# A change to a kernel

A Trainium2 kernel in raw Bass. Each change is traced through the code before it is run; then its result is given, and at the end why.

## The inputs

From the reference program:

~~~python
D_MODEL = 1024
BATCH = 1
SEQ = 256
DEPTH = 2
HEAD_DIM = 64
D_MIX = D_MODEL
GROUP_W = D_MIX // 4
N_HEADS_A = GROUP_W // HEAD_DIM
N_HEADS_B = GROUP_W // HEAD_DIM
N_GROUPS_C = 4
N_GROUPS_D = 4
MOBA_BLOCK = 256
MOBA_TOPK = 3
QBLOCK = 128
ROPE_THETA = 500000.0
ROPE_DIM = HEAD_DIM // 4
SGU_CHUNK = 128
POOL_WINDOWS = (2, 4, 8, 16)
D_FF = 2816
CONV_WIDTH = 3
DN_ALPHA = (2 * DEPTH) ** 0.25
DN_BETA = (8 * DEPTH) ** -0.25
LN_EPS = 1e-5
IN_SIZES = (GROUP_W, GROUP_W, GROUP_W, GROUP_W, GROUP_W, GROUP_W, N_HEADS_B, GROUP_W, GROUP_W, GROUP_W)
IN_SPLITS = tuple(int(s) for s in np.cumsum(IN_SIZES)[:-1])
N_IN = int(sum(IN_SIZES))
CHUNK = 64
DN_HEADS = 8
DN_DK = 128
DN_DV = 128
DN_WIDTH = DN_HEADS * DN_DK
CONV_K = 4
SA_HEADS = 8
SA_HD = 128
SA_WIDTH = SA_HEADS * SA_HD
IDX_HEADS = 8
IDX_HD = 64
TOPK_MAX = 256
Q_BLOCK = 128
XA_HEADS = 4
XA_HD = 256
XA_WIDTH = XA_HEADS * XA_HD
N_MEM = 256
ROPE_DIV = 4
D_FF_2 = ((8 * D_MODEL // 3 + 255) // 256) * 256
def setup_inputs(seed=0):
    out = dict(first_inputs(seed))
    for name, value in second_inputs(seed + 1).items():
        if name != "x":
            out[name + "_2"] = value
    return out
def setup_inputs(seed=0):
    import zlib
    import numpy as np
    out = dict(_drawn_inputs(seed))
    spreads = {}
    factors = {'b_forget': 33.104,
     'sgu_ln_g': 3.576,
     'sgu_ln_b': 5.495,
     'norm_mem_2': 8.0,
     'dn_norm_2': 14.483,
     'norm_final_2': 8.074,
     'norm_ffn_2': 5.857}
    for name, (base, spread) in spreads.items():
        noise = np.random.default_rng([zlib.crc32(name.encode()), seed]).standard_normal(out[name].shape)
        drawn = base * np.exp(spread * noise) if base else spread * noise
        out[name] = __import__('jax').numpy.asarray(drawn.astype(out[name].dtype))
    for name, factor in factors.items():
        out[name] = (out[name] * factor).astype(out[name].dtype)
    return out
~~~

## The kernel

This version passes the check below. Parts that the changes do not touch are left out, as marked.

~~~python
from contextlib import ExitStack
import numpy as np
import concourse.bass as bass
from concourse import mybir
F32 = mybir.dt.float32
F32R = mybir.dt.float32r
I32 = mybir.dt.int32
ALU = mybir.AluOpType
ACT = mybir.ActivationFunctionType
AX_X = mybir.AxisListType.X
P = 128
T = 256
# ... lines 13 to 15 left out
DEPTH = 2
# ... lines 17 to 35 left out
    at, out = 0, {}
# ... lines 37 to 65 left out
    at = t[None, None, None, :]
# ... lines 67 to 102 left out
    def step(self, ins):
        self.n += 1
        ins.then_inc(self.sem, 1)
        self.eng.wait_ge(self.sem, self.n)
# ... lines 107 to 174 left out
    def up(self, name, *key, by=1):
        sem = self.handle(name)
        assert (name, *key) not in self.value, (name, key)
        self.count[BOTH_BLOCKS.get(name, name)] += by
        self.value[(name, *key)] = self.count[BOTH_BLOCKS.get(name, name)]
        return sem, by
    def at(self, name, *key):
        sem = self.handle(name)
        return sem, (self.known[(name, *key)] if self.known else 1)
class Area:
    def __init__(self, nc, start, end):
        self.nc, self.at, self.end = nc, start, end
# ... lines 187 to 207 left out
class Stream:
    def __init__(self, sig, raw, hi, lo, units):
        self.sig, self.raw, self.hi, self.lo, self.units = sig, raw, hi, lo, units
        self.sources, self.halves, self.ends, self.begun, self.hooks = [], [], {}, {}, {}
# ... lines 212 to 227 left out
    def send(self, sp, upto):
        sig = self.sig
        for n in range(self.sent, min(upto, len(self.sources))):
            source, count, last = self.sources[n]
            if n >= RAWS:
                sp.wait_ge(*sig.at("low", self.sources[n - RAWS][2]))
            sp.dma_start(self.raw[:, n % RAWS, 0:count * HW], source).then_inc(*sig.up(f"loaded{n % RAWS}", n, by=16))
            self.sent = n + 1
# ... lines 236 to 238 left out
        sig = self.sig
# ... lines 240 to 248 left out
        sig = self.sig
# ... lines 250 to 253 left out
    def act(self, act, pos):
        for q in range(self.at_act, pos // 2 + 1):
            for h in (range(HALVES) if q == 0 else (q + HALVES - 1,)):
                self.high(act, h)
            if q in self.ends and self.ends[q].act is not None:
                self.ends[q].act(act)
        self.at_act = max(self.at_act, pos // 2 + 1)
# ... lines 261 to 269 left out
    def dve(self, dve, pos):
        for q in range(self.at_dve, pos // 2 + 1):
            if q in self.ends and self.ends[q].dve is not None:
                self.ends[q].dve(dve)
            if ("dve", q) in self.hooks:
                self.hooks["dve", q](dve)
        self.at_dve = max(self.at_dve, pos // 2 + 1)
    def pe(self, pe, pos):
        sig = self.sig
# ... lines 279 to 316 left out
class Mixer1:
    def __init__(self, net, l):
        self.net, self.l = net, l
# ... lines 320 to 323 left out
        sig = net.sig
        def copied(name, dst, bank, unit):
            def act(act):
                act.wait_ge(*sig.at("product", unit().last))
                act.activation(dst, bank[:, :].rearrange("p (i t) -> p i t", i=2), ACT.Copy).then_inc(*sig.up("in_out", l, name))
# ... lines 329 to 349 left out
        def fm(name, bank, act, need=(), halves=2):
# ... lines 351 to 362 left out
        for n, (k, after) in enumerate(((4, "sgu"), (6, "pool"), (0, "A"), (2, "B"))):
# ... lines 364 to 371 left out
        self.units = [u[n] for n in ("gate", "cvdp", "cu", "aq", "ak", "bq", "bk", "abv", "o0", "o1", "o2", "o3")]
        self.groups = [("A", 0, self.aqk, 0, 0), ("A", 1, self.aqk, 0, 0), ("B", 0, self.bqk, 2, 256), ("B", 1, self.bqk, 2, 256)]
    def at(self, half):
        return 2 * (self.u["gate"].first + half)
    def pe(self, pe):
        net, l, sig = self.net, self.l, self.net.sig
        K, main, m = net.K, net.main, net.mem1
# ... lines 379 to 383 left out
        def scores(g):
            name, qt, qk, y0, v0 = self.groups[g]
            nk, q0 = (qt + 1) * P, qt * P
# ... lines 387 to 492 left out
    def act(self, act):
        net, l, sig = self.net, self.l, self.net.sig
        main, m = net.main, net.mem1
        def exponentials(g):
            name, qt, qk, y0, v0 = self.groups[g]
            nk = (qt + 1) * P
# ... lines 499 to 504 left out
        def turned_copy(g):
            name, qt, qk, y0, v0 = self.groups[g]
            n = 4 * (qt + 1)
            act.wait_ge(*sig.at("turned", l, g))
            act.activation(m["pt"][g][:, :, :], net.t1[g][:, 0:n * P].rearrange("p (n q) -> p n q", n=n), ACT.Copy
                           ).then_inc(*sig.up("turned_copy", l, g))
# ... lines 511 to 523 left out
        act.activation(lf[:, 2, :], lf[:, 1, :], ACT.Exp, scale=-1.0).then_inc(*sig.up("forget_exp", l))
# ... lines 525 to 530 left out
        act.wait_ge(*sig.at("banded", l))
# ... lines 532 to 537 left out
        for i in range(2):
            act.activation(net.ys[0][:, 6 + i, :], net.pool_bank[:, i * 256:(i + 1) * 256], ACT.Copy,
                           scale=net.prm(l, "pool_scale")[:, i:i + 1]).then_inc(*sig.up("y_high", l, "pool", i))
        main.act(act, self.at(13))
        high("sgu", 0, net.ys[0][:, 4:6, :], m["sgu"][:, :, :], ("sgu_done", l))
        main.act(act, self.at(14))
        exponentials(0)
# ... lines 545 to 553 stand in the diff
        main.act(act, self.at(20))
        weighted_high(0)
        turned_copy(2)
# ... lines 557 to 565 left out
        net, l, sig = self.net, self.l, self.net.sig
        main, m = net.main, net.mem1
# ... lines 568 to 573 left out
    def dve(self, dve):
        net, l, sig = self.net, self.l, self.net.sig
        K, main, m, prm = net.K, net.main, net.mem1, net.prm
        step = net.dve_chain.step
        lf = m["lf"]
        y, ab, lg = lf[:, 0, :], lf[:, 1, :], lf[:, 2, :]
        def weigh(g):
            name, qt, qk, y0, v0 = self.groups[g]
            nk = (qt + 1) * P
            sm = m["sm"][g][:, :, 0:nk]
            v = net.s1[g][:, 0:4 * nk].rearrange("p (h k) -> p h k", h=4)
            if name == "B":
                mask = m["forget"][:, qt, :, 0:nk]
            else:
                mask = K("causal").rearrange("p (q k) -> p q k", q=2)[:, qt:qt + 1, 0:nk].to_broadcast([P, 4, nk])
# ... lines 589 to 591 left out
            dve.tensor_tensor(sm, v, mask, ALU.add).then_inc(*sig.up("masked", l, g))
# ... lines 593 to 595 left out
        def normalise(g):
            name, qt, qk, y0, v0 = self.groups[g]
            nk = (qt + 1) * P
            sm = m["sm"][g][:, :, 0:nk]
            dve.wait_ge(*sig.at("exped", l, g))
            step(dve.reciprocal(m["rc"][:, g, :], m["sum"][:, g, :]))
            dve.tensor_tensor(sm, sm, m["rc"][:, g, :].unsqueeze(2).to_broadcast([P, 4, nk]), ALU.mult
                              ).then_inc(*sig.up("normed", l, g))
# ... lines 604 to 648 left out
        for i in range(2):
            dve.scalar_tensor_tensor(net.ys[1][:, 6 + i, :], net.pool_bank[:, i * 256:(i + 1) * 256],
                                     prm(l, "pool_scale")[:, i:i + 1], net.ys[0][:, 6 + i, :].bitcast(F32),
                                     ALU.mult, ALU.subtract).then_inc(*sig.up("y_low", l, "pool", 1 - i))
# ... lines 653 to 664 left out
        for i in range(2):
            dve.tensor_tensor(net.ys[1][:, 4 + i, :], m["sgu"][:, i, :], net.ys[0][:, 4 + i, :].bitcast(F32), ALU.subtract
# ... lines 667 to 676 stand in the diff
            c = slice(qt * P, (qt + 1) * P)
            dve.wait_ge(*sig.at("y_high", l, name, qt))
            dve.tensor_tensor(net.ys[1][:, y0:y0 + 2, c], net.o1[g % 2][:, 0:256].rearrange("p (i q) -> p i q", i=2),
                              net.ys[0][:, y0:y0 + 2, c].bitcast(F32), ALU.subtract).then_inc(*sig.up("y_low", l, name, qt))
        main.dve(dve, self.at(27))
class Feed1:
    def __init__(self, net, l):
        self.net, self.l = net, l
        sig, chunk, m = net.sig, net.chunk1, net.mem1
# ... lines 686 to 688 left out
        self.units = []
        ready = net.norm_ready("ln1", l)
        def conv_unit(n, i, val):
# ... lines 692 to 694 left out
            view = bank[:, :].rearrange("p (i t) -> p i t", i=2)
# ... lines 696 to 711 left out
            def act(act):
                act.wait_ge(*sig.at("product", u.last))
                if n >= 3:
                    act.wait_ge(*(sig.at("hid", l, (n - 3) // 2) if (n - 3) % 2 else sig.at("silu", l, (n - 3) // 2)))
                for j in range(2):
                    ins = act.activation(cb[:, j, :], view[:, j, :], ACT.Identity, scale=taps[:, 2, c0 + j:c0 + j + 1],
                                         bias=bias[:, c0 + j:c0 + j + 1])
                ins.then_inc(*sig.up("affine", l, n))
                if n:
                    late(act, n - 1)
                if n == 21:
                    late(act, n)
# ... lines 724 to 745 left out
            def dve(dve):
                dve.wait_ge(*sig.at("hid_high", l, i))
                dve.tensor_tensor(net.hs1[1][:, 2 * (i % 3):2 * (i % 3) + 2, :], m["hid"][:, i % 2, :, :],
                                   net.hs1[0][:, 2 * (i % 3):2 * (i % 3) + 2, :].bitcast(F32), ALU.subtract
                                   ).then_inc(*sig.up("hid_low", l, i))
# ... lines 751 to 766 left out
        net, l = self.net, self.l
# ... lines 768 to 772 left out
    def end(self):
# ... lines 774 to 783 stand in the diff
    def __init__(self, net, key, l, y, after, last):
        self.net, self.key, self.l, self.y, self.after, self.last = net, key, l, y, after, last
        self.tb = [net.bank[i] for i in range(4)]
        self.more = ("o" if key == "ln1" else "down", l)
    def end(self):
        return 2 * (self.after().last + 1)
    def pe(self, pe):
        net, sig, k_l = self.net, self.net.sig, (self.key, self.l)
# ... lines 792 to 803 left out
        net, sig, k_l = self.net, self.net.sig, (self.key, self.l)
# ... lines 805 to 818 left out
    def dve(self, dve):
        net, sig, k_l = self.net, self.net.sig, (self.key, self.l)
        step = net.dve_chain.step
        net.main.dve(dve, self.end())
        for tt in range(TT):
            for half in range(2):
                c = slice(half * HALF, (half + 1) * HALF)
                if tt == TT - 1 and half == 1:
                    dve.wait_ge(*sig.at("product", self.after().last))
                else:
                    dve.wait_ge(*sig.at("summed", self.more, tt, half))
# ... lines 830 to 836 left out
        for tt in range(TT):
# ... lines 838 to 840 left out
            for half in range(2):
# ... lines 842 to 852 left out
                ins.then_inc(*sig.up("x_final", 2 * tt + half))
        if self.last:
            dve.wait_ge(*sig.at("x_final", 3))
# ... lines 856 to 866 left out
    def pool(self, pool):
        net, sig, k_l = self.net, self.net.sig, (self.key, self.l)
# ... lines 869 to 873 left out
        for tt in range(TT):
            for half in range(2):
                c = slice(half * HALF, (half + 1) * HALF)
                net.main.pool(pool, self.end() + 2 * (4 if self.key == "ln1" else 2) * (2 * tt + half))
                pool.wait_ge(*sig.at("xn", *k_l, tt, half))
                net.pool_chain.step(pool.tensor_tensor(net.xtok[:, tt, c], net.xn[:, tt, c], rows[:, 0, c], ALU.mult))
                pool.tensor_tensor(net.xtok[:, tt, c], net.xtok[:, tt, c], rows[:, 1, c], ALU.add
# ... lines 881 to 886 stand in the diff
            sp.dma_start(net.ln_rows[self.key][:, :, :], net.ln_dram(1, self.key)).then_inc(
                *sig.up("ln_rows_" + self.key, 1, by=16))
# ... lines 889 to 899 left out
class Norm2:
    def __init__(self, net, key, l, after=None, more=None):
        self.net, self.key, self.l, self.after, self.more = net, key, l, after, more
        self.tb = [net.bank[i] for i in range(4)]
        self.gain = net.prm2(l, key)
    def end(self):
        return 2 * (self.after().last + 1)
    def pe(self, pe):
        net, sig, k_l = self.net, self.net.sig, (self.key, self.l)
# ... lines 909 to 918 left out
    def act(self, act):
        net, sig, k_l = self.net, self.net.sig, (self.key, self.l)
# ... lines 921 to 927 left out
        for i in range(4):
            act.wait_ge(*sig.at("turned_x", *k_l, i))
            for j in range(2):
                k = 2 * i + j
                ins = act.activation(net.xs[0][:, k, :], self.tb[i][:, j * T:(j + 1) * T], ACT.Copy,
                                     scale=self.gain[:, k:k + 1])
            ins.then_inc(*sig.up("x_turned_high", *k_l, i))
    def dve(self, dve):
        net, sig, k_l = self.net, self.net.sig, (self.key, self.l)
        step = net.dve_chain.step
        if self.after is not None:
            net.main.dve(dve, self.end())
        for tt in range(TT):
            for half in range(2):
                c = slice(half * HALF, (half + 1) * HALF)
                if self.after is not None:
                    if tt == TT - 1 and half == 1:
                        dve.wait_ge(*sig.at("product", self.after().last))
# ... lines 946 to 971 left out
    def sp(self, sp):
        return
class Final:
    def __init__(self, net, after, more):
        self.net, self.after, self.more = net, after, more
    def end(self):
        return 2 * (self.after().last + 1)
# ... lines 979 to 981 left out
        net, sig, main = self.net, self.net.sig, self.net.main
# ... lines 983 to 996 left out
        net, sig = self.net, self.net.sig
        step = net.dve_chain.step
# ... lines 999 to 1022 left out
    def sp(self, sp):
        net, sig = self.net, self.net.sig
        net.main.send(sp, len(net.main.sources))
        sp.wait_ge(*sig.at("turned_x", "norm_ffn", DEPTH - 1, 3))
        sp.dma_start(net.mem2["gain"][:, :], net.a["norm_final"].to_broadcast([P, D])).then_inc(*sig.up("gain_loaded", by=16))
        for tt in range(TT):
            for half in range(2):
                c = slice(half * HALF, (half + 1) * HALF)
                sp.wait_ge(*sig.at("finished", tt, half))
                sp.dma_start(net.out[tt * P:(tt + 1) * P, c], net.xn2[:, tt, c]).then_inc(*sig.up("stored", tt, half, by=16))
        sp.wait_ge(*sig.at("stored", 1, 1))
class Feed2:
    def __init__(self, net, l):
        self.net, self.l = net, l
        sig, chunk, m = net.sig, net.chunk2, net.mem2
        ready = net.norm_ready("norm_ffn", l)
        self.units, self.down = [], []
# ... lines 1040 to 1052 left out
            def act(act):
                act.wait_ge(*sig.at("product", u.last))
                if i >= 2:
                    act.wait_ge(*sig.at("hid", "second", l, i - 2))
                act.activation(m["gates"][:, i % 2, :, :], bank[:, :].rearrange("p (i t) -> p i t", i=2), ACT.Silu
                               ).then_inc(*sig.up("silu", "second", l, i))
                if i:
                    high(act, i - 1)
            def dve(dve):
                if i:
                    low(dve, i - 1)
# ... lines 1064 to 1068 left out
            def act(act):
                if i == 10:
                    high(act, i)
            def dve(dve):
                dve.wait_ge(*sig.at("product", u.last))
                dve.wait_ge(*sig.at("silu", "second", l, i))
                if i >= 2:
                    dve.wait_ge(*sig.at("hid_low", "second", l, i - 2))
                dve.tensor_tensor(m["hid"][:, i % 2, :, :], m["gates"][:, i % 2, :, :],
                                  bank[:, :].rearrange("p (i t) -> p i t", i=2), ALU.mult).then_inc(*sig.up("hid", "second", l, i))
                if i == 10:
                    low(dve, i)
# ... lines 1081 to 1090 left out
        net, l = self.net, self.l
# ... lines 1092 to 1095 left out
    def end(self):
        return 2 * (self.units[-1].last + 1)
    def pe(self, pe):
        self.net.main.pe(pe, self.end())
    def act(self, act):
        self.net.main.act(act, self.end() - (2 * HALVES if self.l == DEPTH - 1 else 0))
    def dve(self, dve):
        self.net.main.dve(dve, self.end())
    def pool(self, pool):
        self.net.main.pool(pool, self.end())
class Mixer2:
    def __init__(self, net, l):
        self.net, self.l = net, l
        sig, chunk, m = net.sig, net.chunk2, net.mem2
        xs, bank = net.xs, net.bank
# ... lines 1111 to 1114 left out
        def add(name, layout, x, banks_used, release, act=None, dve=None, parts=None, **more):
# ... lines 1116 to 1145 left out
            def act(act):
                act.wait_ge(*sig.at("product", u[name].last))
                if c >= 2:
                    act.wait_ge(*sig.at("silu2", l, c - 2))
                for j in range(2):
                    ins = act.activation(cb[:, j, :], two(b)[:, j, :], ACT.Copy, scale=taps[:, 3, c0 + j:c0 + j + 1])
                ins.then_inc(*sig.up("affine2", l, c))
                if before is not None:
                    silu(act, before)
            def dve(dve):
                dve.wait_ge(*sig.at("affine2", l, c))
                for tap in (1, 2, 3):
                    for j in range(2):
                        ins = dve.scalar_tensor_tensor(cb[:, j, tap:T], two(b)[:, j, 0:T - tap], taps[:, 3 - tap, c0 + j:c0 + j + 1],
                                                       cb[:, j, tap:T], ALU.mult, ALU.add)
                    if tap < 3:
                        net.dve_chain.step(ins)
                ins.then_inc(*sig.up("tapped2", l, c))
# ... lines 1164 to 1168 left out
            def act(act):
                act.wait_ge(*sig.at("product", u[name].last))
                act.activation(dst, two(b), ACT.Silu).then_inc(*sig.up("in_out2", l, name))
                if before is not None:
                    silu(act, before)
            add(name, "features", xs, [b], ("in_out2", l, name), act=act)
        b, before = 5, None
        for hf in range(2):
# ... lines 1177 to 1184 left out
            def act(act):
                act.wait_ge(*sig.at("product", u[name].last))
                act.activation(dst, two(b), ACT.Copy).then_inc(*sig.up("in_out2", l, name))
# ... lines 1188 to 1191 left out
            def act(act):
                act.wait_ge(*sig.at("product", u[name].last))
                for tt in range(TT):
                    ins = act.activation(dst[:, tt, :], bank[bs[tt]][:, :], ACT.Copy)
                ins.then_inc(*sig.up("in_out2", l, name))
# ... lines 1197 to 1237 left out
            def act(act):
                if k == 2 and n == 3:
                    merged_high(act, 3)
            def dve(dve):
                acc, gate = m["acc"][:, 2 * n:2 * n + 2, :], m["gate"][:, n % 2, :, :]
                dve.wait_ge(*sig.at("product", u[name].last))
                dve.wait_ge(*sig.at("gated", l, k, n))
                if k == 0:
                    dve.scalar_tensor_tensor(acc, gate, 1.0, two(b), ALU.add, ALU.mult).then_inc(*sig.up("merged", l, k, n))
                else:
                    net.dve_chain.step(dve.scalar_tensor_tensor(gate, gate, 1.0, two(b), ALU.add, ALU.mult))
                    dve.tensor_tensor(acc, acc, gate, ALU.add).then_inc(*sig.up("merged", l, k, n))
                if k == 2 and n:
                    merged_low(dve, n - 1)
                if k == 2 and n == 3:
                    merged_low(dve, 3)
# ... lines 1254 to 1277 left out
        for n in range(4):
            self.order.append(f"out{n}")
            u[f"out{n}"] = Unit([(chunk(l, f"out{n}"), 2)], (2 * n, n == 3), [v[:, 2 * n:2 * n + 2, :] for v in m["ms"]],
# ... lines 1281 to 1299 stand in the diff
        for name, gap in gaps:
            at += gap
            out[name] = at
        return out
    def at(self, half):
        return 2 * (self.u["sm"].first + half)
    def step_at(self, hf, name):
        return self.at(0) + self.steps[hf][name]
    def rope_hooks(self, name, dst, j, perm, cos, sin):
        net, l, sig, m = self.net, self.l, self.net.sig, self.net.mem2
# ... lines 1310 to 1316 left out
        def dve(dve):
            self.turn_pair(dve, dst, j, rot[:, :].rearrange("p (i t) -> p i t", i=2), cos, sin)
        self.u[name].hooks = {("pe", 2): pe, ("dve", 3): dve}
    def turn_pair(self, dve, raw, j, rot, cos, sin):
        net, l, sig, m = self.net, self.l, self.net.sig, self.net.mem2
# ... lines 1322 to 1326 left out
        dve.tensor_tensor(r, rot, sin.unsqueeze(1).to_broadcast([P, w, T]), ALU.mult).then_inc(*sig.up("rot_read", l, j))
# ... lines 1328 to 1331 left out
        net, l, sig = self.net, self.l, self.net.sig
        K, main, m, bank = net.K, net.main, net.mem2, net.bank
# ... lines 1334 to 1357 left out
        for hf in range(2):
# ... lines 1359 to 1405 left out
        net, l, sig = self.net, self.l, self.net.sig
        K, main, m, bank = net.K, net.main, net.mem2, net.bank
# ... lines 1408 to 1467 left out
    def solve_pe(self, pe, hf):
        net, l, sig = self.net, self.l, self.net.sig
        K, main, m, bank = net.K, net.main, net.mem2, net.bank
        h = m["half"]
        yd, cp = bank[0:2], bank[2:4]
        both = [slice(c * CH, (c + 1) * CH) for c in range(2)]
# ... lines 1474 to 1480 left out
        for lv in range(1, 6):
# ... lines 1482 to 1501 left out
        for g in range(2):
# ... lines 1503 to 1506 left out
            mm.then_inc(*sig.up("solved", l, hf, g))
# ... lines 1508 to 1512 left out
        net, l, sig = self.net, self.l, self.net.sig
        K, main, m, bank = net.K, net.main, net.mem2, net.bank
# ... lines 1515 to 1554 left out
    def index_pe(self, pe, qt, half):
        net, l, sig, m = self.net, self.l, self.net.sig, self.net.mem2
        nk = (qt + 1) * P
        net.main.pe(pe, self.at(half))
        if qt == 0:
            pe.wait_ge(*sig.at("roped2", l, 10))
# ... lines 1561 to 1566 stand in the diff
                           m["ik"][r, 0:nk], start=True, stop=True)
        mm.then_inc(*sig.up("index_scored", l, qt))
    def scores_pe(self, pe, g):
        net, l, sig, m = self.net, self.l, self.net.sig, self.net.mem2
        qt, h0 = g // 2, 4 * (g % 2)
        nk = (qt + 1) * P
# ... lines 1573 to 1578 stand in the diff
        mm.then_inc(*sig.up("scored2", l, g))
    def turn_pe(self, pe, g):
        net, l, sig, m = self.net, self.l, self.net.sig, self.net.mem2
# ... lines 1582 to 1589 left out
        net, l, sig, m = self.net, self.l, self.net.sig, self.net.mem2
        qt, h0 = g // 2, 4 * (g % 2)
# ... lines 1592 to 1600 left out
        net, l, sig, m = self.net, self.l, self.net.sig, self.net.mem2
# ... lines 1602 to 1609 left out
        net, l, sig, m = self.net, self.l, self.net.sig, self.net.mem2
# ... lines 1611 to 1617 left out
        net, l, sig, m = self.net, self.l, self.net.sig, self.net.mem2
# ... lines 1619 to 1628 left out
    def act(self, act):
        net, l, sig = self.net, self.l, self.net.sig
        K, main, m, bank = net.K, net.main, net.mem2, net.bank
        def key_log(hf, j, b):
            act.wait_ge(*sig.at("key_sum", l, hf, j))
            act.activation(m["keys"][:, j, :, :], bank[b][:, :].rearrange("p (i t) -> p i t", i=2), ACT.Ln, bias=K("eps")
                           ).then_inc(*sig.up("key_logged", l, hf, j))
# ... lines 1636 to 1645 stand in the diff
        act.activation(m["beta"][:, :], m["small"][:, 0, :], ACT.Exp, scale=-1.0).then_inc(*sig.up("beta_exp", l))
        act.activation(m["ea"][:, :], net.prm2(l, "a_log")[0:8, :], ACT.Exp).then_inc(*sig.up("alog", l))
        act.wait_ge(*sig.at("absed2", l))
        act.activation(m["lf2"][:, :], m["ab2"][:, :], ACT.Exp, scale=-1.0).then_inc(*sig.up("decay_exp", l))
# ... lines 1650 to 1653 left out
        act.activation(m["rowq"][:, 3, :], m["ab2"][:, :], ACT.Exp, scale=-1.0).then_inc(*sig.up("ged", l))
# ... lines 1655 to 1658 left out
        for hf in range(2):
# ... lines 1660 to 1710 left out
    def chain_act(self, act, hf, key_log):
        net, l, sig = self.net, self.l, self.net.sig
        K, main, m, bank = net.K, net.main, net.mem2, net.bank
# ... lines 1714 to 1742 left out
        for tt in range(TT):
# ... lines 1744 to 1748 left out
            act.activation(m["o_ms"][:, pr], m["o_ms"][:, pr], ACT.Exp, scale=-0.5).then_inc(*sig.up("o_root", l, hf, tt))
# ... lines 1750 to 1754 left out
    def index_act(self, act, qt):
        net, l, sig, m = self.net, self.l, self.net.sig, self.net.mem2
        nk = (qt + 1) * P
        act.wait_ge(*sig.at("index_scored", l, qt))
        if qt:
            act.wait_ge(*sig.at("index_summed", l, 0))
# ... lines 1761 to 1764 left out
    def exponentials(self, act, g):
        net, l, sig, m = self.net, self.l, self.net.sig, self.net.mem2
        act.wait_ge(*sig.at("shifted2", l, g))
        nk = m["sm"][g].shape[2]
        for h in range(4):
            src = m["sm"][g][:, h, :] if g < 4 else net.dense[g - 4][:, h * T:(h + 1) * T]
            ins = act.activation(m["sm"][g][:, h, :], src, ACT.Exp, bias=m["mx2"][:, g, h:h + 1],
                                 scale=P ** -0.5 if g < 4 else T ** -0.5, accum_out=m["sum2"][:, g, h:h + 1])
        ins.then_inc(*sig.up("exped2", l, g))
    def turned_copy(self, act, g):
        net, l, sig, m = self.net, self.l, self.net.sig, self.net.mem2
        n = m["pt"][g].shape[1]
        src = net.sparse[g] if g < 4 else net.dense[g - 4]
        act.wait_ge(*sig.at("turned2", l, g))
        act.activation(m["pt"][g][:, :, :], src[:, 0:n * P].rearrange("p (n q) -> p n q", n=n), ACT.Copy
                       ).then_inc(*sig.up("turned_copy2", l, g))
    def attended(self, g):
        net, m = self.net, self.net.mem2
# ... lines 1783 to 1789 left out
        l, sig = self.l, self.net.sig
        src, pair, key = self.attended(g)
        act.wait_ge(*sig.at("weighted2", l, g))
        act.activation(pair[0], src, ACT.Copy).then_inc(*sig.up("o_high", l, *key))
    def weighted_low(self, dve, g):
        l, sig = self.l, self.net.sig
        src, pair, key = self.attended(g)
        dve.wait_ge(*sig.at("o_high", l, *key))
        dve.tensor_tensor(pair[1], src, pair[0].bitcast(F32), ALU.subtract).then_inc(*sig.up("o_low", l, *key))
    def pool(self, pool):
        self.net.main.pool(pool, 2 * (self.units[-1].last + 1))
    def dve(self, dve):
# ... lines 1802 to 1809 stand in the diff
        dve.wait_ge(*sig.at("in_out2", l, "sm"))
# ... lines 1811 to 1826 left out
        dve.tensor_tensor(ab.rearrange("p (c i) -> p c i", c=NCH), v, v[:, :, CH - 1:CH].to_broadcast([8, NCH, CH]),
                          ALU.subtract).then_inc(*sig.up("gced", l))
# ... lines 1829 to 1834 left out
        dve.tensor_copy(m["tokq"][:, :, :, :], bank[3][:, 0:TT * QTY * 8].rearrange("p (t q h) -> p t q h", t=TT, q=QTY)
                        ).then_inc(*sig.up("token_rows", l))
# ... lines 1837 to 1842 left out
        for hf in range(2):
# ... lines 1844 to 1892 left out
        self.normalise(dve, 4)
        self.normalise(dve, 5)
        main.dve(dve, self.at(104))
        self.weighted_low(dve, 4)
# ... lines 1897 to 1923 stand in the diff
        step, h, tokq = net.dve_chain.step, m["half"], m["tokq"]
# ... lines 1925 to 1928 left out
        main.dve(dve, self.step_at(hf, "spread"))
# ... lines 1930 to 1965 left out
            dve.tensor_tensor(h["at"][:, pr, :], squares(tt), h["e"][:, pr, :], ALU.mult).then_inc(*sig.up("at_made", l, hf, tt))
# ... lines 1967 to 1971 left out
        for tt in range(TT):
# ... lines 1973 to 1979 left out
            dve.tensor_tensor(h["ti"][:, pr, :], K("eye").unsqueeze(1).to_broadcast([P, 4, CH]), h["ti"][:, pr, :],
                              ALU.subtract).then_inc(*sig.up("begun", l, hf, tt))
    def solve_dve(self, dve, hf):
        net, l, sig = self.net, self.l, self.net.sig
        K, main, m, bank = net.K, net.main, net.mem2, net.bank
        step, h = net.dve_chain.step, m["half"]
        lev = K("levels").rearrange("p (l i) -> p l i", l=6)
        def four(b):
# ... lines 1988 to 2000 stand in the diff
                dve.wait_ge(*(sig.at("kept", l, hf, g, lv - 1) if lv > 1 else sig.at("t_begun", l, hf, g)))
                ins = dve.tensor_tensor(h["ti"][:, pr, :], h["ti"][:, pr, :], four(2 + g), ALU.subtract)
# ... lines 2003 to 2010 stand in the diff
    def scan_dve(self, dve, hf, unit_key):
        net, l, sig = self.net, self.l, self.net.sig
        K, main, m, bank = net.K, net.main, net.mem2, net.bank
        step, h = net.dve_chain.step, m["half"]
# ... lines 2015 to 2028 stand in the diff
                if c:
                    dve.wait_ge(*sig.at("o_done", l, hf, c - 1))
                for hh in range(4):
                    at = (c + 1) * CH - 1
# ... lines 2033 to 2038 stand in the diff
            pr = slice(4 * tt, 4 * tt + 4)
# ... lines 2040 to 2052 left out
        for tt in range(TT):
            c = slice(tt * P, (tt + 1) * P)
            hi, lo = (w[:, 4 * hf:4 * hf + 4, c] for w in m["o"][0])
            dve.wait_ge(*sig.at("o_high", l, 0, hf, tt))
            dve.tensor_tensor(lo, h["ot"][:, tt, :, :], hi.bitcast(F32), ALU.subtract).then_inc(*sig.up("o_low", l, 0, hf, tt))
# ... lines 2058 to 2069 stand in the diff
        dve.wait_ge(*sig.at("index_summed", l, qt))
    def index_mask(self, dve, qt, between):
        net, l, sig, m = self.net, self.l, self.net.sig, self.net.mem2
        step, nk = net.dve_chain.step, (qt + 1) * P
        sc, wk = m["sc"][:, 0:nk], m["wk"][:, 0:nk]
# ... lines 2075 to 2081 left out
        step(dve.tensor_scalar(m["mask"][:, qt, 0:nk], wk, -NEG, None, ALU.mult))
    def weigh(self, dve, g):
        net, l, sig, m = self.net, self.l, self.net.sig, self.net.mem2
        step = net.dve_chain.step
        sm, mx = m["sm"][g], m["mx2"][:, g, :]
        nk = sm.shape[2]
# ... lines 2088 to 2090 left out
            step(dve.tensor_tensor(sm, src, m["mask"][:, g // 2:g // 2 + 1, 0:nk].to_broadcast([P, 4, nk]), ALU.add))
# ... lines 2092 to 2095 left out
    def normalise(self, dve, g):
        net, l, sig, m = self.net, self.l, self.net.sig, self.net.mem2
        sm = m["sm"][g]
        dve.wait_ge(*sig.at("exped2", l, g))
        net.dve_chain.step(dve.reciprocal(m["rc2"][:, g, :], m["sum2"][:, g, :]))
        dve.tensor_tensor(sm, sm, m["rc2"][:, g, :].unsqueeze(2).to_broadcast([P, 4, sm.shape[2]]), ALU.mult
                          ).then_inc(*sig.up("normed2", l, g))
class Net:
    def __init__(self, nc, ctx, a, out, known):
        self.nc, self.a, self.out = nc, a, out
        self.sig = sig = Signals(nc, ctx, known)
# ... lines 2107 to 2115 left out
        self.bank = [banks(nc, f"bank{i}", i) for i in range(8)]
# ... lines 2117 to 2119 left out
        self.dve_chain, self.pool_chain = (Chain(None, sig.handle(n)) for n in ("dve_step", "pool_step"))
# ... lines 2121 to 2139 left out
    def K(self, name):
        c = CC[name]
        return self.const[:, c] if c.stop <= NCC2 else self.more[:, c.start - NCC2:c.stop - NCC2]
# ... lines 2143 to 2186 left out
    def second_memory(self, area):
        nc = self.nc
        self.mem2 = m = {}
        self.tables = area.take("tables", [P, 4, T])
        start = area.at
        def place(name, at, shape, dt=F32):
            return Area(nc, start + 1024 * at, SBUF_END).take(name, shape, dt)
# ... lines 2194 to 2201 stand in the diff
            h[n] = place(n, 32 + 4 * i, [P, NP, CH if n in SQUARES else P])[:, :, :]
            if other in SQUARES:
                h[other] = h[n]
            elif other:
                h[other] = place(other, 32 + 4 * i, [P, NP, P])[:, :, :]
# ... lines 2207 to 2236 left out
        m["tokq"] = rest.take("tokq", [P, TT, QTY, 8])
        m["half_bias"], m["m8"] = rest.take("half_bias", [P, 24]), rest.take("m8", [P, 8])
        m["mx2"], m["sum2"], m["rc2"] = (rest.take(n, [P, 6, 4]) for n in ("mx2", "sum2", "rc2"))
        m["o_ms"] = rest.take("o_ms", [P, NP])
# ... lines 2241 to 2246 stand in the diff
        return self.par[:, l, PC1[name]]
# ... lines 2248 to 2269 left out
    def run(self):
        nc, sig, a, main, const = self.nc, self.sig, self.a, self.main, self.const
        xT = self.xn[:, :, :].rearrange("p t (k c) -> p (t k) c", c=T)
        with nc.Block() as block:
            @block.sync
            def _(sp):
                sp.dma_start(xT, a["xT"]).then_inc(*sig.up("x_loaded", by=16))
                main.send(sp, 3)
                sp.dma_start(self.par[:, 0, :], a["par1"][0]).then_inc(*sig.up("par_loaded", 0, by=16))
                sp.dma_start(const[:, 0:NCC0], a["const"][:, 0:NCC0]).then_inc(*sig.up("const_loaded", by=16))
                main.send(sp, 5)
                sp.dma_start(self.more[:, :], a["const"][:, NCC2:NCC]).then_inc(*sig.up("more_loaded", by=16))
                sp.dma_start(self.mem1["rows"][:, :, :], a["rows1"].rearrange("(o l) n -> o l n", o=1).to_broadcast([P, DEPTH, 512])
                             ).then_inc(*sig.up("rows_loaded", by=16))
                main.send(sp, 7)
                sp.dma_start(self.xtok[:, :, :], a["x"].rearrange("(t p) d -> p t d", p=P)).then_inc(*sig.up("x_tok_loaded", by=16))
                main.send(sp, 9)
                for key in ("ln1", "ln2"):
                    sp.dma_start(self.ln_rows[key][:, :, :], self.ln_dram(0, key)).then_inc(*sig.up("ln_rows_" + key, 0, by=16))
                sp.dma_start(self.par[:, 1, :], a["par1"][1]).then_inc(*sig.up("par_loaded", 1, by=16))
# ... lines 2290 to 2296 stand in the diff
                for s in self.stages:
# ... lines 2298 to 2387 left out
~~~

## The check

Each version is built for the chip and then run in the instruction-level simulator with its race detector on. The run must end, and the outputs must be finite and agree with the reference within bounds. A version can fail by a data race, a semaphore race, a deadlock, NaN or inf, wrong values, a read of memory that it has not written, or a refusal by the build. The simulator fills memory that was never written with NaN and refuses most reads of bytes that still belong to an earlier tile.

## Change 1, to the kernel above

~~~diff
--- before.py
+++ after.py
@@ -545,9 +545,9 @@
         main.act(act, self.at(16))
         exponentials(1)
         main.act(act, self.at(17))
+        turned_copy(0)
+        main.act(act, self.at(18))
         exponentials(2)
-        main.act(act, self.at(18))
-        turned_copy(0)
         main.act(act, self.at(19))
         turned_copy(1)
         exponentials(3)
@@ -667,10 +667,10 @@
                               ).then_inc(*sig.up("y_low", l, "sgu", i))
         weigh(1)
         normalise(0)
+        normalise(1)
         weigh(2)
-        normalise(1)
+        normalise(2)
         weigh(3)
-        normalise(2)
         normalise(3)
         for g in range(4):
             name, qt, qk, y0, v0 = self.groups[g]
@@ -774,10 +774,49 @@
         return 2 * (self.units[-1].last + 1)
     def pe(self, pe):
         self.net.main.pe(pe, self.end())
+    def after_unit(self, n):
+        return 2 * (self.units[n].last + 1)
+    def sp(self, sp):
+        net, sig, m = self.net, self.net.sig, self.net.mem2
+        return
     def act(self, act):
-        self.net.main.act(act, self.end())
+        net, sig, m, main = self.net, self.net.sig, self.net.mem2, self.net.main
+        if self.l == DEPTH - 1:
+            main.act(act, self.after_unit(16))
+            act.wait_ge(*sig.at("reduced"))
+            act.activation(net.tables[:, 2:4, :], m["angle"][:, :, :], ACT.Sin).then_inc(*sig.up("sined", 0))
+            act.activation(m["half_sine"][:, :, :], m["angle"][:, :, :], ACT.Sin, scale=0.5).then_inc(*sig.up("sined", 1))
+        main.act(act, self.end())
     def dve(self, dve):
-        self.net.main.dve(dve, self.end())
+        net, sig, m, main = self.net, self.net.sig, self.net.mem2, self.net.main
+        if self.l == DEPTH - 1:
+            step = net.dve_chain.step
+            magic = 1.5 * 2.0 ** 23
+            c1 = 6.28125
+            c2 = float((np.float32(2 * np.pi - c1).view(np.int32) // 4096 * 4096).astype(np.int32).view(np.float32))
+            c3 = 2 * np.pi - c1 - c2
+            pos, a, k, h = m["pos"][:, :], m["angle"][:, :, :], m["turns"][:, :, :], m["half_sine"][:, :, :]
+            main.dve(dve, self.after_unit(4))
+            dve.wait_ge(*sig.at("pos_loaded"))
+            step(dve.tensor_copy(pos, m["turns"][:, 0, :].bitcast(I32)))
+            for j in range(2):
+                ins = dve.tensor_scalar(a[:, j, :], pos, net.K("freq")[:, j:j + 1], None, ALU.mult)
+            step(ins)
+            main.dve(dve, self.after_unit(7))
+            step(dve.tensor_scalar(k, a, 1.0 / (2 * np.pi), magic, ALU.mult, ALU.add))
+            step(dve.tensor_scalar(k, k, magic, None, ALU.subtract))
+            main.dve(dve, self.after_unit(10))
+            for c in (c1, c2):
+                step(dve.scalar_tensor_tensor(a, k, -c, a, ALU.mult, ALU.add))
+            main.dve(dve, self.after_unit(13))
+            step(dve.scalar_tensor_tensor(a, k, -c3, a, ALU.mult, ALU.add))
+            dve.tensor_scalar(a, a, 3.1415925, -3.1415925, ALU.min, ALU.max).then_inc(*sig.up("reduced"))
+            main.dve(dve, self.after_unit(19))
+            dve.wait_ge(*sig.at("sined", 1))
+            step(dve.tensor_tensor(h, h, h, ALU.mult))
+            main.dve(dve, self.after_unit(22))
+            step(dve.tensor_scalar(net.tables[:, 0:2, :], h, -2.0, 1.0, ALU.mult, ALU.add))
+        main.dve(dve, self.end())
     def pool(self, pool):
         self.net.main.pool(pool, self.end())
 class Norm1:
@@ -881,6 +920,11 @@
                                    ).then_inc(*sig.up("x_tok", *k_l, 2 * tt + half))
     def sp(self, sp):
         net, sig = self.net, self.net.sig
+        if self.key == "ln1" and self.l == DEPTH - 1:
+            net.main.send(sp, net.main.halves[self.after().last][0] + 1)
+            sp.wait_ge(*sig.at("banded", self.l))
+            sp.dma_start(net.mem2["turns"][:, 0, :].bitcast(I32), net.a["positions"].to_broadcast([P, T])
+                         ).then_inc(*sig.up("pos_loaded", by=16))
         net.main.send(sp, net.main.halves[self.after().last][0] + 1 + (5 if self.last else 12 if self.key == "ln1" else 9))
         if self.l == 0:
             sp.wait_ge(*sig.at("x_tok", self.key, 0, 3))
@@ -1281,19 +1325,15 @@
                                 [net.y[:, tt * D:(tt + 1) * D] for tt in range(TT)], [("merged_low", l, n)], more=("out", l))
         u["out0"].need = u["out0"].need + [("gated", l, 1, 3), ("merged", l, 1, 3)]
         self.units = [u[n] for n in self.order]
-        self.steps = [self.places(0, 32), self.places(1, 76)]
+        self.steps = [self.places(0, 32), self.places(1, 79)]
     def sp(self, sp):
         net, l, sig, m = self.net, self.l, self.net.sig, self.net.mem2
-        if l == 0:
-            sp.wait_ge(*sig.at("x_final", 3))
-            sp.dma_start(m["turns"][:, 0, :].bitcast(I32), net.a["positions"].to_broadcast([P, T])
-                         ).then_inc(*sig.up("pos_loaded", by=16))
         net.main.send(sp, net.main.halves[self.u["sm"].first + 76][0])
         sp.wait_ge(*sig.at("scored2", l, 3))
         sp.dma_start(m["mem"], net.a["mem"].rearrange("(t p) d -> p t d", p=P)).then_inc(*sig.up("mem_loaded", l, by=16))
     def places(self, hf, start):
         gaps = ([("spread", 0), ("spread_e", 2 if hf == 0 else 1), ("k0", 2 if hf == 0 else 1), ("k1", 1), ("v0", 1), ("v1", 1), ("q0", 1), ("q1", 1), ("beta", 1),
-                 ("g0", 1), ("g1", 1), ("lower0", 2), ("lower1", 1)] + [(f"{n}{lv}", 1) for lv in range(1, 6) for n in ("y", "c")]
+                 ("g0", 1), ("g1", 1), ("lower0", 2), ("lower1", 1)] + [(f"{n}{lv}", 2 if hf == 0 and f"{n}{lv}" in ("c1", "y3", "c4") else 1) for lv in range(1, 6) for n in ("y", "c")]
                 + [("solved", 1)] + [(f"{n}{c}", g) for c in range(NCH) for n, g in (("w", 2), ("o", 1))]
                 + [("tail0", 4), ("tail1", 1)])
         at, out = start, {}
@@ -1561,6 +1601,7 @@
             pe.wait_ge(*sig.at("o_dn", l, 1, 1))
         else:
             pe.wait_ge(*sig.at("in_out2", l, "sv1"))
+            pe.wait_ge(*sig.at("index_summed", l, 0))
         for h in range(8):
             r = slice((h % 2) * 64, (h % 2 + 1) * 64)
             mm = pe.matmul(net.index[qt][h % 2][:, (h // 2) * nk:(h // 2 + 1) * nk], m["iq"][r, h // 2, qt * P:(qt + 1) * P],
@@ -1573,6 +1614,8 @@
         pe.wait_ge(*sig.at("relued", l, qt))
         if g == 0:
             pe.wait_ge(*sig.at("roped2", l, 8))
+        if g == 3:
+            pe.wait_ge(*sig.at("index_summed", l, 1))
         for h in range(4):
             mm = pe.matmul(net.sparse[g][:, h * nk:(h + 1) * nk], m["sq"][:, h0 + h, qt * P:(qt + 1) * P], m["sk"][:, h0 + h, 0:nk],
                            start=True, stop=True)
@@ -1636,10 +1679,6 @@
             act.wait_ge(*sig.at("key_logged", l, hf, j))
             act.activation(m["keys"][:, j, :, :], m["keys"][:, j, :, :], ACT.Exp, scale=-0.5
                            ).then_inc(*sig.up("key_inverse", l, hf, j))
-        if l == 0:
-            act.wait_ge(*sig.at("reduced"))
-            act.activation(net.tables[:, 2:4, :], m["angle"][:, :, :], ACT.Sin).then_inc(*sig.up("sined", 0))
-            act.activation(m["half_sine"][:, :, :], m["angle"][:, :, :], ACT.Sin, scale=0.5).then_inc(*sig.up("sined", 1))
         main.act(act, self.at(2))
         act.preload_act_table_set("natural_log_exp_and_others")
         act.wait_ge(*sig.at("in_out2", l, "sm"))
@@ -1802,8 +1841,6 @@
         net, l, sig = self.net, self.l, self.net.sig
         K, main, m, bank = net.K, net.main, net.mem2, net.bank
         step, prm = net.dve_chain.step, net.prm2
-        if l == 0:
-            self.angles(dve)
         dve.tensor_scalar(m["half_bias"][:, :], prm(l, "b_gate"), 0.5, None, ALU.mult).then_inc(*sig.up("half_bias", l))
         y, ab, lf, small, rowq = m["y2"][:, :], m["ab2"][:, :], m["lf2"][:, :], m["small"], m["rowq"]
         dve.memset(m["on2"][:, :], 1.0).then_inc(*sig.up("ones_set2", l))
@@ -1897,27 +1934,6 @@
         main.dve(dve, self.at(105))
         self.weighted_low(dve, 5)
         main.dve(dve, 2 * (self.units[-1].last + 1))
-    def angles(self, dve):
-        net, sig, m = self.net, self.net.sig, self.net.mem2
-        K, step = net.K, net.dve_chain.step
-        magic = 1.5 * 2.0 ** 23
-        c1 = 6.28125
-        c2 = float((np.float32(2 * np.pi - c1).view(np.int32) // 4096 * 4096).astype(np.int32).view(np.float32))
-        c3 = 2 * np.pi - c1 - c2
-        pos, a, k, h = m["pos"][:, :], m["angle"][:, :, :], m["turns"][:, :, :], m["half_sine"][:, :, :]
-        dve.wait_ge(*sig.at("pos_loaded"))
-        step(dve.tensor_copy(pos, m["turns"][:, 0, :].bitcast(I32)))
-        for j in range(2):
-            ins = dve.tensor_scalar(a[:, j, :], pos, K("freq")[:, j:j + 1], None, ALU.mult)
-        step(ins)
-        step(dve.tensor_scalar(k, a, 1.0 / (2 * np.pi), magic, ALU.mult, ALU.add))
-        step(dve.tensor_scalar(k, k, magic, None, ALU.subtract))
-        for c in (c1, c2, c3):
-            step(dve.scalar_tensor_tensor(a, k, -c, a, ALU.mult, ALU.add))
-        dve.tensor_scalar(a, a, 3.1415925, -3.1415925, ALU.min, ALU.max).then_inc(*sig.up("reduced"))
-        dve.wait_ge(*sig.at("sined", 1))
-        step(dve.tensor_tensor(h, h, h, ALU.mult))
-        step(dve.tensor_scalar(net.tables[:, 0:2, :], h, -2.0, 1.0, ALU.mult, ALU.add))
     def prepare_dve(self, dve, hf, unit_key):
         net, l, sig = self.net, self.l, self.net.sig
         K, main, m, bank = net.K, net.main, net.mem2, net.bank
@@ -1988,13 +2004,12 @@
             return bank[b][:, 0:T].rearrange("p (n i) -> p n i", n=4)
         main.dve(dve, self.step_at(hf, "lower1"))
         for lv in range(1, 6):
-            main.dve(dve, self.step_at(hf, f"y{lv}"))
             for g in range(2):
                 pr = slice(4 * g, 4 * g + 4)
                 dve.wait_ge(*sig.at("lower", l, hf, g, lv))
                 dve.tensor_tensor(h["y"][:, pr, :], four(g), lev[:, lv:lv + 1, :].to_broadcast([P, 4, CH]), ALU.mult
                                   ).then_inc(*sig.up("masked2", l, hf, g, lv))
-            main.dve(dve, self.step_at(hf, f"c{lv}"))
+            main.dve(dve, self.step_at(hf, f"y{lv}"))
             for g in range(2):
                 pr = slice(4 * g, 4 * g + 4)
                 dve.wait_ge(*sig.at("cross", l, hf, g, lv))
@@ -2003,8 +2018,8 @@
                 if lv < 5:
                     ins = dve.tensor_tensor(h["t"][:, pr, :], h["t"][:, pr, :], four(g), ALU.subtract)
                 ins.then_inc(*sig.up("kept", l, hf, g, lv))
+            main.dve(dve, self.step_at(hf, f"c{lv}"))
         dve.memset(h["st"][:, 0, :, :], 0.0).then_inc(*sig.up("state", l, hf, 0))
-        main.dve(dve, self.step_at(hf, "solved"))
         for g in range(2):
             dve.wait_ge(*sig.at("solved", l, hf, g))
             dve.tensor_copy(h["u"][:, 4 * g:4 * g + 4, :], bank[g][:, :].rearrange("p (n i) -> p n i", n=4)).then_inc(*sig.up("u_kept", l, hf, g))
@@ -2015,14 +2030,13 @@
         z = m["set"][hf][3]
         for c in range(NCH):
             tt, r = c // 2, slice((c % 2) * CH, (c % 2 + 1) * CH)
-            main.dve(dve, self.step_at(hf, f"w{c}"))
             dve.wait_ge(*sig.at("ws", l, hf, c))
             if c == 0:
                 for g in range(2):
                     dve.wait_ge(*sig.at("u_kept", l, hf, g))
             dve.tensor_tensor(h["vn"][r, :, :], h["u"][r, tt * 4:tt * 4 + 4, :], bank[0][r, :].rearrange("p (h d) -> p h d", h=4),
                               ALU.subtract).then_inc(*sig.up("vnew", l, hf, c))
-            main.dve(dve, self.step_at(hf, f"o{c}"))
+            main.dve(dve, self.step_at(hf, f"w{c}"))
             if c + 1 < NCH:
                 dve.wait_ge(*sig.at("k_done", l, hf, c))
                 dve.wait_ge(*sig.at("state", l, hf, c))
@@ -2033,6 +2047,7 @@
                     ins = dve.scalar_tensor_tensor(h["st"][:, (c + 1) % 2, hh, :], h["st"][:, c % 2, hh, :], h["ge"][:, hh, at:at + 1],
                                                    bank[2][:, hh * P:(hh + 1) * P], ALU.mult, ALU.add)
                 ins.then_inc(*sig.up("state", l, hf, c + 1))
+            main.dve(dve, self.step_at(hf, f"o{c}"))
             if hf == 0:
                 unit_key(1, c)
         for tt in range(TT):
@@ -2058,12 +2073,12 @@
     def index_sum(self, dve, qt):
         net, l, sig, m = self.net, self.l, self.net.sig, self.net.mem2
         step, nk = net.dve_chain.step, (qt + 1) * P
-        sc = m["sc"][:, 0:nk]
+        sc, summed = m["sc"][:, 0:nk], net.index_sums[qt][:, 0:nk]
         mask = net.K("chunk_causal").rearrange("p (q k) -> p q k", q=2)[:, qt, 0:nk]
         dve.wait_ge(*sig.at("relued", l, qt))
         for h in range(8):
-            ins = dve.scalar_tensor_tensor(sc, m["r"][qt][:, (h % 2) * 4 + h // 2, :], m["tokq"][:, qt, 4, h:h + 1],
-                                           mask if h == 0 else sc, ALU.mult, ALU.add)
+            ins = dve.scalar_tensor_tensor(sc if h == 7 else summed, m["r"][qt][:, (h % 2) * 4 + h // 2, :],
+                                           m["tokq"][:, qt, 4, h:h + 1], mask if h == 0 else summed, ALU.mult, ALU.add)
             if h < 7:
                 step(ins)
         ins.then_inc(*sig.up("index_summed", l, qt))
@@ -2194,8 +2209,8 @@
         def pair(name, at):
             return [place(f"{name}_{n}", at + 8 * i, [P, KD, T], F32R)[:, :, :] for i, n in enumerate(("hi", "lo"))]
         m["set"] = [[place(f"{n}_set{hf}", 16 * hf + 4 * i, [P, 4, T])[:, :, :] for i, n in enumerate("qkvz")] for hf in range(2)]
-        m["pos"], m["turns"] = place("pos", 16, [P, T]), place("turns", 17, [P, 2, T])
-        m["angle"], m["half_sine"] = place("angle", 19, [P, 2, T]), place("half_sine", 21, [P, 2, T])
+        m["pos"], m["turns"] = place("pos", 0, [P, T]), place("turns", 1, [P, 2, T])
+        m["angle"], m["half_sine"] = place("angle", 3, [P, 2, T]), place("half_sine", 5, [P, 2, T])
         m["half"] = h = {}
         for i, (n, other) in enumerate((("kb", "w"), ("kd", None), ("vb", "u"), ("at", None), ("mt", "sq"), ("ti", None), ("e", "t"),
                                         ("es", "y"))):
@@ -2241,6 +2256,7 @@
         m["mem_bn"], m["mem_mv"] = rest.take("mem_bn", [P, TT, 2, 6]), rest.take("mem_mv", [P, TT, 2])
         m["mem_ms"], m["mem_rs"] = rest.take("mem_ms", [P, TT]), rest.take("mem_rs", [P, TT])
         self.index = [[self.bank[0], self.bank[1]], [banks(nc, "index2", 2, 2), banks(nc, "index6", 6, 2)]]
+        self.index_sums = [self.bank[2], self.bank[7]]
         self.sparse = [self.bank[0], self.bank[1], self.index[1][0], self.index[1][1]]
         self.dense = [banks(nc, "dense0", 0, 2), self.index[1][0]]
     def prm(self, l, name):
@@ -2290,7 +2306,7 @@
                 sp.dma_start(const[:, NCC0:NCC2], a["const"][:, NCC0:NCC2]).then_inc(*sig.up("const_rest", by=16))
                 sp.dma_start(self.par2[:, :, :], a["par2"].rearrange("l p n -> p l n")).then_inc(*sig.up("par2_loaded", by=16))
                 for s in self.stages:
-                    if isinstance(s, (Norm1, Norm2, Mixer2, Final)):
+                    if isinstance(s, (Norm1, Feed1, Norm2, Mixer2, Final)):
                         s.sp(sp)
             @block.tensor
             def _(pe):
~~~

### Trace

1. Hunks in order.
   - Mixer1 act: `turned_copy(0)` now precedes `exponentials(2)`.
   - Mixer1 dve: `normalise(1)` precedes `weigh(2)`, and `normalise(2)` precedes `weigh(3)`.
   - Feed1: gains `after_unit`, an empty `sp`, and in layer 1 the angle work (`pos_loaded`, `reduced`, `sined`; `pos`, `turns`, `angle`, `half_sine`, `tables`).
   - Norm1.sp: issues the positions DMA after `banded`.
   - Mixer2 init, sp and places: start 79, the positions DMA removed, three gaps widened to 2.
   - index_pe and scores_pe: new waits on `index_summed`.
   - Mixer2 act and dve: the angle code removed.
   - solve_dve and scan_dve: `main.dve` calls moved after the waits.
   - index_sum: accumulates in `index_sums` (banks 2 and 7).
   - second_memory: `pos`, `turns`, `angle`, `half_sine` move to KiB 0, 1, 3, 5.
   - Block: Feed1 joins the sp stages.

2. Can the Mixer1 reorder form a cycle?
   - ACT order is exp0, exp1, copy0, exp2, copy1, exp3. DVE order is weigh1, norm0, norm1, weigh2, norm2, weigh3, norm3.
   - copy0 waits `turned` 0, which needs `normed` 0, which needs `exped` 0: done earlier on ACT.
   - exp2 needs weigh2, which follows norm1, which needs `exped` 1: already issued.
   - exp3 needs weigh3, after norm2, after `exped` 2, which precedes exp3. norm3 needs exp3, the last.
   - copy0 now sits after `main.act(act, self.at(17))`. `self.high(act, h)` runs with `q + HALVES - 1`, so ACT's weight halves run ahead of its position. The PE body is left out, so its place for the turn is unseen, but no printed line closes a cycle.

3. Positions DMA: which weights does SP send first?
   - `net.main.halves[self.after().last][0] + 1` covers the sources of the mixer's last unit, so the `banded` wait withholds no weight that the mixer needs.
   - `banded` is produced in Mixer1 of the same layer, before its attention groups. SP passes.
   - `pos_loaded` is raised once, by 16, and the old issue in Mixer2 is removed, so the key assert in `up` holds.

4. Angle handshake in Feed1.
   - DVE issues `reduced` after `after_unit(13)`, then continues to `after_unit(19)` and waits `sined` 1.
   - ACT reaches `after_unit(16)` and waits `reduced`. On its way, conv unit n waits results such as `hid` (n-3)//2; at n = 16, 13 is odd, so `hid` 6.
   - DVE holds nothing between `reduced` and unit 19 that waits for the sine, so ACT gets those results. ACT's sine precedes its units beyond about 17, and DVE at unit 19 needs their `affine`, which ACT emits after the sine.
   - No cycle. Indices run to 22, and there are 22 conv units (`n == 21`) plus down units, so `units[22]` exists.

5. Dependences inside the arithmetic.
   - `step` follows every producer that feeds the next operation: copy to `pos`, the two products (the last carries the count, on one queue), the two for `k`, the c1, c2 and c3 updates.
   - The clamp raises `reduced`. ACT reads `angle` only after it.
   - `half_sine` is squared after `sined` 1. `tables` 0:2 follow a step.
   - The sequence c1, c2, c3 is unchanged.

6. Do the new addresses hit live bytes later?
   - `q_set0` is KiB 0 to 4 and `k_set0` 4 to 8, so all four buffers (0 to 7) lie under them.
   - Those sets are written in Mixer2 after `product` of its own units, whose inputs come through the last Norm1. That Norm1's DVE part follows Feed1's final stepped read of `h`, and ACT's sine reads are covered by `sined`. Ordered.
   - Earlier: do mem1 buffers lie at KiB 0 to 7 during Feed1? The mem1 layout is left out. The positions DMA is tied to `banded`, and the DVE writes come after unit 4 of the feed.
   - `tables` is also written earlier now; its overlap with mem1 is equally unseen.

7. `net.K("freq")` is read earlier, in Feed1. Its bytes come from a constant DMA issued before the stages. The old `angles` had no wait of its own on it. Whether an omitted line orders Feed1's read behind that DMA is unseen.

8. index_sum operands.
   - Each instruction takes `r` from SBUF and at most one tensor from PSUM (`summed`), output fp32. The Trainium skill's PSUM page allows VectorE one PSUM tensor input and 4-byte writes. 256 columns fill half a bank.
   - At h = 0 the input is `mask`; at h = 7 the output is `sc`; each intermediate is stepped. No column is read before h = 0 writes it.

9. Bank 2, qt = 0.
   - `index[0]` is banks 0 and 1; index_pe(0) waits `o_dn` (1, 1), after the scan's use of bank 2.
   - The next printed PE writer of bank 2 is index_pe(1), whose banks are 2, 3, 6, 7. It now waits `index_summed` 0.
   - Omitted rope lines choose `rot`'s bank; unseen.

10. Bank 7, qt = 1.
    - PE wrote banks 6 and 7, ACT read them, and DVE waits `relued` 1 before writing bank 7.
    - `sparse[3]` is banks 6 and 7: the g == 3 wait on `index_summed` 1 covers it. g = 2 uses banks 2 and 3, with qt 0's sum already finished.
    - Scores g = 0 and 1 use banks 0 and 1. Deadlock? index_sum(1) needs only `relued` 1, which precedes scores of g = 2 and 3. Closed on the printed lines.

11. Places, hf 0.
    - spread_e 2, k0 4, k1 to q1 reach 9, beta 10, g0 and g1 12, lower1 15. Ten entries plus 3 extra give 28, solved 29.
    - w and o add 12: 41. tail0 45, tail1 46. Start 32 gives 78, below 79.
    - hf 1 shifts by 3, the same as hf 0's growth.

12. Do the moved `main.dve` calls starve PE?
    - DVE now waits `lower` lv having run hooks only to c(lv-1), one or two positions behind y(lv). Positions are half units of q, so the lag is at most one q.
    - At w0 it trails from c5 through solved (+1) and w (+2): 3 positions, 1.5 q.
    - PE would stall only if a unit it streams there needs a DVE release from that same short span; a release normally belongs to an earlier unit of the same bank. The unit bank lists are omitted.
    - `kept` still follows `cross`, and `vnew` still follows `u_kept`. `unit_key(1, c)` still follows `main.dve(o)`.

13. Removed block: the SP wait on `x_final` 3 guarded only the positions write under the old addresses. The following `send` carries its own `low` waits. Nothing printed relied on it.

14. Weighing: no printed line shows a fault. The riskiest new access is the DVE accumulation in banks 2 and 7, closed by the two new `index_summed` waits. Residual doubts are the mem1 overlap, the order of the `freq` read and the hook lag; the mem1 overlap and the hook lag rest on omitted lines. The forecast is a pass.

Verdict before the run: it passes the check (chance of passing: 68 in 100).

### Result

The version passed the check.

## Why change 1 passed

A near version failed with a data race:

~~~text
PsumBankConflict: PSUM bank conflict (core 0): PE WRITE(index2) and the earlier DVE READ(bank2) both use PSUM bank 2, partitions 0-31, and nothing orders them: the earlier instruction is DVE instruction #768 and engine PE is only synchronized with DVE instructions through #760.
[cut]
~~~

From that version to this one:

~~~diff
--- before.py
+++ after.py
@@ -1602,4 +1602,5 @@
         else:
             pe.wait_ge(*sig.at("in_out2", l, "sv1"))
+            pe.wait_ge(*sig.at("index_summed", l, 0))
         for h in range(8):
             r = slice((h % 2) * 64, (h % 2 + 1) * 64)
~~~

The riskiest move puts the running sum of `index_sum` in PSUM. `self.index_sums = [self.bank[2], self.bank[7]]`: for qt 0, instruction h = 0 writes `summed`, h = 1 to 6 read and write it, and h = 7 reads it into `sc` and raises `index_summed`. `index_pe` for qt 1 then writes `index2`, banks 2 and 3. The added `pe.wait_ge(*sig.at("index_summed", l, 0))` makes PE wait for that last read.

The near version lacks only this line. Its message names PE WRITE(index2) against an earlier DVE READ(bank2): DVE #768, with PE synchronized only through #760. #768 is likely an instruction of the qt 0 sum. The `index_summed` wait visible in `index_act` holds ACT; in the near version PE has none before these matmuls.

In the kernel before the change the sum stayed in `sc`, in SBUF, so PE had no such read to wait for.

The rule comes from the message and the Trainium skill's PSUM page: two engines on one bank and 32-partition quadrant must be ordered, reads included. Bank 7 has the same shape and is covered by the `g == 3` wait on `index_summed` 1; its removal is not run.

On a chip. No chip run of this version is shown, and a pass in the simulator leaves that open.

The trace in hindsight. Step 9 decided it: it found that the next printed PE writer of bank 2 is `index_pe` for qt 1 and that it "now waits `index_summed` 0", exactly the line the near version lacks. Step 10 did the same for bank 7.

Recounted: hf 0 ends at 32 + 46 = 78, below 79.

Step 2 (PE's place for the turn), step 6 (mem1 overlap), step 9 (`rot`'s bank) and step 12 (hook lag) rest on left-out lines. Step 4 takes `units[16]` for conv unit 16, a guess, since the list's order is left out. The pass settles these doubts for the simulator only.

To carry over. When an accumulator moves from SBUF into a PSUM bank that a later matmul reuses, check that PE waits for the accumulator's last reader, since the wait on the earlier evacuation no longer covers that bank.
